# A change to a kernel

A Trainium2 kernel in raw Bass. Each change is traced through the code before it is run; then its result is given, and at the end why.

## The inputs

From the reference program:

~~~python
D_MODEL = 1024
BATCH = 1
SEQ = 512
DEPTH = 2
GRID_W = 64
CTX_LEN = 256
HEAD_DIM = 64
ROPE_THETA = 10000.0
Q_BLOCK = 128
RMS_EPS = 1e-6
H_A = 8
NOPE_A = 64
ROPE_A = 32
V_A = 64
Q_LORA = 384
KV_LORA = 256
H_B = 8
KV_B = 2
G_B = H_B // KV_B
AB_IN = Q_LORA + KV_LORA + ROPE_A + H_B * HEAD_DIM + 2 * KV_B * HEAD_DIM
AB_OUT = H_A * V_A + H_B * HEAD_DIM
H_C = 16
WIN_R = 8
WIN_C = 16
C_WIDTH = H_C * HEAD_DIM
N_GROUPS = 4
EXPERTS_PER_GROUP = 8
N_EXPERTS = N_GROUPS * EXPERTS_PER_GROUP
TOP_K = 2
D_EXPERT = 512
MOE_BLOCK = 128
N_EVEN = (DEPTH + 1) // 2
N_ODD = DEPTH // 2
RET_HEADS = 4
RET_HEAD_DIM = 128
RET_CHUNK = 128
DSA_HEADS = 8
DSA_HEAD_DIM = 64
DSA_PATTERNS = ((128, 1), (512, 4), (2048, 16))
DSA_BLOCK = 128
T5_BUCKETS = 32
T5_MAX_DIST = 2048
MLSTM_HEADS = 4
MLSTM_HEAD_DIM = 256
MLSTM_CHUNK = 128
MLSTM_CONV = 4
D_FF = 2816
FFN_CONV = 3
LN_EPS = 1e-5
DEEPNORM_ALPHA = (2.0 * DEPTH) ** 0.25
DEEPNORM_BETA = (8.0 * DEPTH) ** -0.25
N_ODD_2 = DEPTH // 2
def setup_inputs(seed=0):
    out = dict(first_inputs(seed))
    for name, value in second_inputs(seed + 1).items():
        if name != "x":
            out[name + "_2"] = value
    return out
def setup_inputs(seed=0):
    import zlib
    import numpy as np
    out = dict(_drawn_inputs(seed))
    spreads = {}
    factors = {'norm_mix': 2.919,
     'mla_q_norm': 5.634,
     'mla_kv_norm': 3.095,
     'gqa_q_norm': 6.619,
     'gqa_k_norm': 6.248,
     'na_rpb': 8.0,
     'moe_b_rg': 8.0,
     'moe_b_re': 4.073,
     'rel_bias_2': 6.45,
     'odd_conv_w_2': 5.348,
     'ffn_conv_b_2': 8.0}
    for name, (base, spread) in spreads.items():
        noise = np.random.default_rng([zlib.crc32(name.encode()), seed]).standard_normal(out[name].shape)
        drawn = base * np.exp(spread * noise) if base else spread * noise
        out[name] = __import__('jax').numpy.asarray(drawn.astype(out[name].dtype))
    for name, factor in factors.items():
        out[name] = (out[name] * factor).astype(out[name].dtype)
    return out
~~~

## The kernel

This version passes the check below. Parts that the changes do not touch are left out, as marked.

~~~python
import math
from contextlib import ExitStack
import numpy as np
import concourse.bass as bass
from concourse import mybir
F32 = mybir.dt.float32
F32R = mybir.dt.float32r
I32 = mybir.dt.int32
ACT = mybir.ActivationFunctionType
ALU = mybir.AluOpType
AX = mybir.AxisListType
PART = 128
BANK = 512
D = 1024
DC = D // PART
CTX, SEQ = 256, 512
TOK = CTX + SEQ
CTX_T, SEQ_T, TOK_T = CTX // PART, SEQ // PART, TOK // PART
# ... lines 19 to 21 left out
ROWS = SEQ // GRID_W
H_A, NOPE_A, ROPE_A, V_A, Q_LORA, KV_LORA = 8, 64, 32, 64, 384, 256
QK_A = NOPE_A + ROPE_A
H_B, KV_B, HEAD = 8, 2, 64
# ... lines 26 to 28 left out
QUERY_COLS = WIN_C
# ... lines 30 to 32 left out
N_GROUPS, PER_GROUP, N_EXPERTS, D_EXPERT = 4, 8, 32, 512
EC = D_EXPERT // PART
SLOTS, SMALL = 64, 32
RET_H, RET_D = 4, 128
# ... lines 37 to 41 left out
FC = D_FF // PART
# ... lines 43 to 46 left out
QUADS, PAIR = PART // QUAD, 2 * QUAD
NORM_GK = H_B // 2
NORM_CQ, NORM_CKV = NORM_GK + 1, NORM_GK + 2
# ... lines 50 to 59 left out
    at = {}
    for b, entries in enumerate(PARAM_BLOCKS):
        r = 0
        for name, rows in entries:
# ... lines 64 to 144 left out
class NormJob:
    def __init__(self, n, src, dst, gain, bias, size, by_column=False):
        self.n, self.src, self.dst, self.gain, self.bias, self.inv_n, self.by_column = n, src, dst, gain, bias, 1.0 / size, by_column
class Load:
    def __init__(self, slot, source, ring, after):
        self.slot, self.source, self.ring, self.after = slot, source, ring, after
class Ready:
    def __init__(self, ahead):
        self.ahead, self.ring, self.after = ahead, None, None
class Product:
    def __init__(self, operands, shape, take, load, engine, finish):
        self.operands, self.shape, self.take, self.load, self.engine, self.finish = operands, shape, take, load, engine, finish
class Ahead:
    def __init__(self, P, pieces, into=None):
        if into is None:
            P.ahead_loads += len(pieces)
        self.pieces, self.into = pieces, P.ahead_in if into is None else into
        self.arrived = 16 * (P.ahead_loads if into is None else len(pieces))
# ... lines 163 to 167 left out
class FirstSlab:
    PARTS = 2
    def __init__(self, nc, P, first, tiles, sem):
        self.nc, self.P, self.first = nc, P, first
        self.hi, self.lo = tiles
        self.rounded, self.split = sem("first_rounded"), sem("first_split")
        self.made = False
# ... lines 175 to 188 left out
class Link:
    def __init__(self, eng, sem):
        self.eng, self.sem, self.n = eng, sem, 0
# ... lines 192 to 195 left out
def scope(nc, ctx, tag):
    sems = []
    def release():
        for s in sems:
            nc.gpsimd.sem_clear(s)
            nc.release_semaphore(s)
    ctx.callback(release)
    def sb(name, shape, dt=F32):
        return ctx.enter_context(nc.sbuf_tensor(f"{tag}_{name}", shape, dt))
    def ps(name, shape):
        return ctx.enter_context(nc.psum_tensor(f"{tag}_{name}", shape, F32))
    def sem(name):
        sems.append(nc.alloc_semaphore(f"{tag}_{name}"))
        return sems[-1]
    return sb, ps, sem
def load_stage(nc, A, K, P, ada):
    with ExitStack() as ctx:
        sb, ps, sem = scope(nc, ctx, "load")
        tokens = sb("tokens", [PART, TOK_T, D])
        rows = sb("rows", [PART, len(PARAM_BLOCKS), PART])
        turned = [ps(f"turned{n}", [PART, 4, PART]) for n in range(4)]
# ... lines 217 to 225 left out
            for name, tile in (("ident", P.ident), ("ones", P.ones), ("pick", P.pick)):
# ... lines 227 to 306 left out
class Conditioning:
    GROUP = 4 * BANK
    GROUPS = DEPTH * 6 * D // (4 * BANK)
    def __init__(self, nc, A, P):
        self.nc, self.A, self.P = nc, A, P
        self.used, self.copied, self.turned, self.biased, self.scaled = (
            nc.alloc_semaphore("ada_" + n) for n in ("used", "copied", "turned", "biased", "scaled"))
        self.slot, self.into, self.arrival, self.reuses = {}, {}, {}, {}
    def place(self, tag, slots, units):
        into = [self.nc.alloc_semaphore(f"ada_{tag}{n}") for n in range(len(slots))]
# ... lines 317 to 321 left out
        self.banks = ExitStack()
        self.rows = sb("rows", [PART, BANK])
# ... lines 324 to 334 left out
    def multiply(self, pe, u):
        g, c = divmod(u, DC)
        pe.wait_ge(self.into[u], self.arrival[u])
        if c == 0 and g >= 2:
            pe.wait_ge(self.copied, g - 1)
        for q in range(4):
            self.nc.tensor.matmul(self.acc[g % 2][q * QUAD:(q + 1) * QUAD, :], self.P.cond[:, c, :],
                                  self.slot[u][:, q * BANK:(q + 1) * BANK], start=c == 0, stop=c == DC - 1).then_inc(self.used, 1)
    def copy(self, act, g):
        act.wait_ge(self.used, 4 * DC * (g + 1))
        if g >= 1:
            act.wait_ge(self.turned, g)
        self.nc.scalar.activation(self.rows[:], self.acc[g % 2][:], ACT.Copy).then_inc(self.copied, 1)
# ... lines 348 to 354 left out
    def bias(self, dve, g):
        l, part = divmod(g, 3)
        P, V, n = self.P, self.nc.vector, self.GROUP // PART
        at = P.col["b_ada"] + g * n
# ... lines 359 to 363 left out
        if part != 1:
            which, name, sc = ((0, "norm_mix", 1), None, (1, "norm_ffn", 4))[part]
# ... lines 366 to 369 left out
class Beside:
    def __init__(self, ada, fetched, units, done):
        self.ada, self.fetched, self.units, self.done = ada, fetched, units, done
# ... lines 373 to 386 left out
class FirstGroup:
    def __init__(self, nc, P, ada, sem):
        self.nc, self.P, self.ada, self.gained = nc, P, ada, sem
# ... lines 390 to 395 left out
    def vector(self, dve):
        P = self.P
        at = P.col["gqa_q_norm"]
        self.nc.vector.tensor_scalar(P.gq_gain[:], P.cols[:, at:at + 1], HEAD ** -0.5, None, ALU.mult).then_inc(self.gained, 1)
        self.ada.bias(dve, 0)
        dve.wait_ge(self.ada.scaled, 1)
class QuadRows:
    def __init__(self, nc, n):
        self.nc, self.m = nc, n // QUADS
# ... lines 405 to 408 left out
    def spread(self, out, pick, rows, into):
        for h in range(2):
            group = slice(h * PAIR, (h + 1) * PAIR)
            for i in range(2):
                last = self.nc.tensor.matmul(out[:, h, i * self.m:(i + 1) * self.m], pick[group, i, :], rows[group, :], start=True, stop=True)
# ... lines 414 to 420 stand in the diff
        quads = [QuadRows(nc, j.n) for j in jobs]
        at = np.cumsum([0] + [j.n // QUADS for j in jobs]).tolist()
        cols = [slice(a, b) for a, b in zip(at, at[1:])]
        squares = [squares_in[:, :, 0:j.n] if squares_in is not None and n == len(jobs) - 1 else sb(f"squares{n}", [PART, C, j.n])
                   for n, j in enumerate(jobs)]
        root = sb("root", [PART, n_tok // QUADS])
        total = ps("total", [PART, BANK])
        spread = ps("spread", [PART, 2, BANK])
        by_half = [spread[:, :, 2 * a:2 * b] for a, b in zip(at, at[1:])]
# ... lines 430 to 434 left out
        summed, rooted, inverted, root_spread = sem("summed"), sem("rooted"), sem("inverted"), sem("root_spread")
        scaled, shifted = sem("scaled"), sem("shifted")
# ... lines 437 to 454 left out
        def _(act):
            for n, j in enumerate(jobs):
                for c, src in enumerate(j.src):
                    if on_dve[c]:
                        continue
                    if center:
                        act.wait_ge(centered, n * C + c + 1)
                    nc.scalar.activation(squares[n][:, c, :], j.dst[c] if center else src, ACT.Square).then_inc(by_act, 1)
            act.wait_ge(summed, 1)
# ... lines 464 to 469 stand in the diff
                        act.wait_ge(scaled, n * C + c + 1)
                        src = dst
                        if j.by_column:
                            src = squares[n][:, c, :].rearrange("p (a j m) -> p a j m", a=ROWS, m=QUERY_COLS)
                            dst = dst.rearrange("p (j a m) -> p a j m", a=ROWS, m=QUERY_COLS)
                        nc.scalar.activation(dst, src, ACT.Identity, bias=j.bias[c]).then_inc(shifted, 1)
# ... lines 476 to 479 left out
        def _(pe):
            if center:
# ... lines 482 to 486 left out
                for n in steps:
                    quads[n].spread(mean_by_half[n], P.pick, mean_rows[:, cols[n]], mean_out)
            for n, j in enumerate(jobs):
                for c in range(C):
                    if on_dve[c]:
                        pe.wait_ge(by_dve, n * n_dve + on_dve[:c].count(True) + 1)
# ... lines 493 to 502 stand in the diff
                for n in steps:
                    beside.tensor(pe, n)
        @block.vector
        def _(dve):
            V = nc.vector
            if center:
                dve.wait_ge(mean_ready, 1)
                V.tensor_scalar(mean_rows[:], mean[:, 0:n_tok // QUADS], -inv_n, None, ALU.mult).then_inc(mean_taken, 1)
                dve.wait_ge(mean_out, 2 * len(jobs))
                for n, j in enumerate(jobs):
                    for c, src in enumerate(j.src):
                        V.tensor_tensor(halves(j.dst[c]), halves(src), mean_by_half[n], ALU.add).then_inc(centered, 1)
            for n, j in enumerate(jobs):
# ... lines 516 to 521 stand in the diff
                dve.wait_ge(by_act, n_act * len(jobs))
# ... lines 523 to 528 stand in the diff
                                           ALU.mult, ALU.mult).then_inc(scaled, 1)
            if beside is not None:
                for n in steps:
                    beside.vector(dve, n)
class LatNorm:
    def __init__(self, nc, P, gain, bias, eps, center):
        self.nc, self.P, self.gain, self.bias, self.eps, self.center = nc, P, gain, bias, eps, center
        self.quads, self.m = QuadRows(nc, SEQ), SEQ // QUADS
        self.x = [P.x[:, c, LAT] for c in range(DC)]
        self.squares = [P.h[:, c, 0:SEQ] for c in range(DC)]
        self.root, self.mean_rows = (P.h[:, n, SEQ:SEQ + self.m] for n in range(2))
        self.on_dve = [not center and c % 3 == 1 for c in range(DC)]
    def place(self, sem, single, pair):
        self.total, self.spread = single[:, 0:self.m], pair[:, :, 0:2 * self.m]
        self.table_loaded, self.mean_ready, self.mean_taken, self.mean_out, self.centered = (
            sem("norm_" + n) for n in ("table_loaded", "mean_ready", "mean_taken", "mean_out", "centered"))
        self.by_act, self.by_dve, self.summed, self.rooted, self.inverted, self.root_spread = (
            sem("norm_" + n) for n in ("by_act", "by_dve", "summed", "rooted", "inverted", "root_spread"))
        self.scaled, self.shifted = sem("norm_scaled"), sem("norm_shifted")
# ... lines 548 to 565 left out
    def scalar(self, act):
        eps = self.P.eps[:, self.eps:self.eps + 1]
# ... lines 568 to 576 left out
        self.nc.scalar.activation(self.root, self.total, ACT.Sqrt, scale=1.0 / D, bias=eps).then_inc(self.rooted, 1)
    def vector(self, dve):
        V = self.nc.vector
# ... lines 580 to 592 left out
    def scale(self, dve, c):
        x = halves(self.x[c])
        self.nc.vector.scalar_tensor_tensor(x, x, self.gain(c), self.spread, ALU.mult, ALU.mult).then_inc(self.scaled, 1)
# ... lines 596 to 604 left out
    def shift(self, act, c, split):
        if self.bias is not None:
            act.wait_ge(split, c + 1)
            self.nc.scalar.activation(self.x[c], self.x[c], ACT.Identity, bias=self.bias(c)).then_inc(self.shifted, 1)
NORM_LAG = 2
def latent_norm_stage(nc, P, K, tag, parts, eps, ahead, beside):
    n_tok, RING = TOK, 3
    m = n_tok // QUADS
    with ExitStack() as ctx:
        sb, ps, sem = scope(nc, ctx, tag)
# ... lines 615 to 619 left out
        spread = [ps(f"spread{n}", [PART, 2, BANK]) for n in range(2)]
        consts_in, pick_in, by_act, by_dve, added = sem("consts_in"), sem("pick_in"), sem("by_act"), sem("by_dve"), sem("added")
        rooted, inverted, spread_ready, scaled = sem("rooted"), sem("inverted"), sem("spread_ready"), sem("scaled")
# ... lines 623 to 669 left out
def modulate_jobs(P, l, which, spans, by_column=False):
    return [NormJob(
        n=t.stop - t.start,
        src=[P.x[:, c, t] for c in range(DC)],
        dst=[P.h[:, c, t] for c in range(DC)],
        gain=[P.scale[:, l, which, c, w:w + 1] for c in range(DC)],
        bias=[P.mod[:, l, 3 * which * DC + c, w:w + 1] for c in range(DC)],
        size=D,
        by_column=by_column and t == LAT,
    ) for t, w in spans]
# ... lines 680 to 684 left out
class SplitProduct:
    def __init__(self, slab, operands, shape, take, engine=None, finish=None):
        self.slab, self.operands, self.shape, self.take, self.engine, self.finish = slab, operands, shape, take, engine, finish
def split_stage(nc, P, tag, x, slabs, products, first, engines=("act", "dve"), banks=8, beside=None, slab=None, later=None, norm=None, lead=1, then=None):
    n_x = x.shape[-1]
    with ExitStack() as ctx:
        sb, ps, sem = scope(nc, ctx, tag)
# ... lines 692 to 694 left out
        bank = [ps(f"bank{b}", [PART, BANK]) for b in range(banks)]
# ... lines 696 to 698 left out
        ready, step, finished = sem("ready"), sem("step"), sem("finished")
        taken = {e: sem(f"taken_{e}") for e in engines}
# ... lines 701 to 742 left out
        def _(pe):
# ... lines 744 to 777 left out
            for n, p in enumerate(products):
# ... lines 779 to 785 left out
                parts = parts_of(p)
# ... lines 787 to 879 left out
def half_slabs(P, w, first=0):
# ... lines 881 to 887 left out
def feature_slab(nc, products, slab, dst, spans, scale=None, func=None):
# ... lines 889 to 899 left out
def product_stage(nc, P, tag, loads, products, engines=("act", "dve"), banks=8, ahead=None, beside=None):
    with ExitStack() as ctx:
        sb, ps, sem = scope(nc, ctx, tag)
        bank = [ps(f"bank{b}", [PART, BANK]) for b in range(banks)]
        rings = sorted({ld.ring for ld in loads if ld.ring is not None})
        loaded = {r: sem(f"loaded{r}") for r in rings}
        ready = sem("ready")
        taken = {e: sem(f"taken_{e}") for e in engines}
# ... lines 908 to 973 left out
def copy_to(nc, dst, scale=None):
# ... lines 975 to 995 left out
def product(operands, shape, take, load=0, engine=None, finish=None):
# ... lines 997 to 1002 left out
    def __init__(self, P, K, kinds, sb, into):
        self.swap = {"swap_" + n: sb("swap_" + n, list(K["swap_" + n].shape)) for n in kinds}
        self.table = {"rope_" + n: sb("rope_" + n, [PART, 2, SEQ]) for n in kinds}
        Ahead.__init__(self, P, [(t[:], K[n]) for n, t in (self.swap | self.table).items()], into)
def rope_stage(nc, P, tag, tables, items, spread, beside, distances):
    with ExitStack() as ctx:
        sb, ps, sem = scope(nc, ctx, tag)
        swap, table = tables.swap, tables.table
        turned = [ps(f"turned{n}", [PART, BANK]) for n in range(2)]
        by_cos = [sb(f"by_cos{n}", [PART, BANK]) for n in range(2)]
        by_sin = [sb(f"by_sin{n}", [PART, BANK]) for n in range(2)]
        swapped, parts, rotated, copied = sem("swapped"), sem("parts"), sem("rotated"), sem("copied")
# ... lines 1015 to 1054 left out
    def __init__(self, q, k, v, keys, at, first, out, bias=None, wide=0, tables=None):
        self.q, self.k, self.v, self.keys, self.at, self.first, self.out = q, k, v, keys, at, first, out
        self.bias, self.wide, self.tables = bias, wide, tables
        self.chunks = keys // PART
def grouped(tiles, make, out):
    return [make(t, t == 0, out if t == tiles - 1 else None) for t in range(tiles)]
def attention_stage(nc, P, tag, turns, ahead=None, tables=None, store=None, also=None, windows=None, rows=None):
    PIECE = 4
    N = len(turns)
    most = max(t.keys for t in turns)
    banks = -(-most // BANK)
    biased = turns[0].bias is not None
    LEAD = 2 if biased and banks == 1 else 1
    RING = LEAD + banks
    pieces = [-(-2 * t.chunks // PIECE) for t in turns]
    before = [sum(pieces[:k]) for k in range(N + 1)]
    group = [sum(t.first for t in turns[:k + 1]) - 1 for k in range(N)]
# ... lines 1072 to 1075 left out
    with ExitStack() as ctx:
        sb, ps, sem = scope(nc, ctx, tag)
# ... lines 1078 to 1083 left out
        turned = [ps(f"turned{n}", [PART, PIECE, PART]) for n in range(RING)]
# ... lines 1085 to 1158 left out
        def _(act):
            def exponent(k, s):
# ... lines 1161 to 1164 left out
                src = (raised if biased else scores)[k % LEAD][s]
# ... lines 1166 to 1249 left out
def latent_mixer(nc, A, K, P, first, ahead, ada):
    with ExitStack() as ctx:
        sb, _, _ = scope(nc, ctx, "l0")
# ... lines 1253 to 1256 left out
        QC, KVC = Q_LORA // PART, KV_LORA // PART
# ... lines 1258 to 1260 left out
        spans = wide(TOK)
        with ExitStack() as wide_in:
# ... lines 1263 to 1279 left out
            early, late = units[0:2], units[2:]
# ... lines 1281 to 1289 left out
        with ExitStack() as low:
# ... lines 1291 to 1301 left out
            parts = [(NORM_CQ, cq[:, c, :], col("mla_q_norm")(c)) for c in range(QC)]
# ... lines 1303 to 1307 left out
            tables = RopeTables(P, K, ("a", "b"), lambda *a: up.enter_context(nc.sbuf_tensor("rope_" + a[0], a[1], F32)), sem("tables_in"))
# ... lines 1309 to 1333 left out
            spread = [(kr[NOPE_A:QK_A, :], ka[NOPE_A:QK_A, h, :]) for h in range(H_A)]
# ... lines 1335 to 1337 left out
        P.o = P.h
# ... lines 1339 to 1351 left out
        sb, _, sem = scope(nc, ctx, "l0w")
# ... lines 1353 to 1362 left out
def out_stage(nc, P, tag, slabs, o, spans, take, first, then=None):
    products = []
    for j in range(DC):
        slab, at = divmod(j * PART, HALF_SLAB)
# ... lines 1367 to 1369 left out
    split_stage(nc, P, tag, o, slabs, products, first, engines=("dve",), then=then)
FIXED = 2
PIECES, WIDE_PIECES = 6, 4
PIECE = 4 * D_EXPERT
class Visit:
    def __init__(self, rank, number, small):
        self.rank, self.number, self.small = rank, number, small
class ExpertPlan:
    RING = 18
    OWN = 13
    def __init__(self, n_tok):
        last = N_EXPERTS - FIXED
# ... lines 1382 to 1392 left out
        ranks = list(range(last, N_EXPERTS))
# ... lines 1394 to 1423 left out
        self.at = {piece: n for n, piece in enumerate(self.order)}
        self.slot, self.nth, self.after = [], [], []
# ... lines 1426 to 1435 left out
class ExpertWeights:
    def __init__(self, nc, A, P, l, plan, sb, sem):
        self.nc, self.A, self.l, self.plan = nc, A, l, plan
        self.raw = [sb(f"raw{n}", [PART, PIECE])[:] for n in range(plan.OWN - 1)]
        self.raw += [P.h[:].rearrange("p c n -> p (c n)")[:, n * PIECE:(n + 1) * PIECE] for n in range(3)]
        self.raw += [P.ahead[:].rearrange("p c n -> p (c n)")[:, n * PIECE:(n + 1) * PIECE] for n in range(2)]
        self.late = sb("late", [PART, PIECE])[:]
        self.raw.append(self.late)
        self.raw_in = [sem(f"raw_in{n}") for n in range(plan.RING)]
# ... lines 1445 to 1459 left out
class RouteInputs:
    LOGITS = N_GROUPS + N_EXPERTS
    def __init__(self, A, K, l, plan, weights, sb, sem):
        self.A, self.K, self.l, self.plan, self.weights = A, K, l, plan, weights
        self.w_route = sb("w_route", [PART, DC, self.LOGITS])
        self.b_route = sb("b_route", [PART, self.LOGITS])
        self.earlier, self.count, self.slot = (sb(n, [PART, PART]) for n in ("earlier", "count", "slot"))
        self.token, self.tie, self.number = sb("token", [PART, TOK_T]), sb("tie", [PART, N_EXPERTS]), sb("number", [PART, 1])
        self.half_row, self.quarter_row = sb("half_row", [PART, plan.main]), sb("quarter_row", [PART, plan.main])
        self.w_in, self.consts_in = sem("w_in"), sem("consts_in")
        self.n_consts = 16 * 10
    def start(self, sp):
        sp.dma_start(self.w_route[:, :, 0:N_GROUPS], rows_of(self.A["moe_w_rg"][self.l])).then_inc(self.w_in, 16)
        sp.dma_start(self.w_route[:, :, N_GROUPS:], rows_of(self.A["moe_w_re"][self.l])).then_inc(self.w_in, 16)
        sp.dma_start(self.b_route[:, 0:N_GROUPS], self.A["moe_b_rg"][self.l:self.l + 1, :].to_broadcast([PART, N_GROUPS])).then_inc(self.consts_in, 16)
        sp.dma_start(self.b_route[:, N_GROUPS:], self.A["moe_b_re"][self.l:self.l + 1, :].to_broadcast([PART, N_EXPERTS])).then_inc(self.consts_in, 16)
        for name, t in (("earlier", self.earlier), ("count", self.count), ("slot", self.slot), ("token", self.token),
                        ("tie", self.tie), ("number", self.number)):
            sp.dma_start(t[:], self.K[name]).then_inc(self.consts_in, 16)
        for name, t in (("half_row", self.half_row), ("quarter_row", self.quarter_row)):
# ... lines 1480 to 1485 stand in the diff
    plan = ExpertPlan(n_tok)
    EXTRA, BLOCKS, MAIN, N = plan.extra, plan.blocks, plan.main, plan.count
    AHEAD, LAST = FIXED * PIECES, N_EXPERTS - FIXED
    PAIRS = -(-N // 2)
# ... lines 1490 to 1496 stand in the diff
        slot_token = sb("slot_token", [PART, BLOCKS], I32)
        row_of = sb("row_of", [PART, NT, 2], I32)
        weight = sb("weight", [PART, NT, 2])
# ... lines 1500 to 1507 left out
        def gather(rows, tokens, into):
            nc.gpsimd.indirect_dma_start(rows, None, P.h_dram[0:n_tok, :], bass.IndirectOffsetOnAxis(ap=tokens, axis=0),
                                         bounds_check=n_tok - 1, oob_is_err=False).then_inc(into, 16)
# ... lines 1511 to 1516 left out
        def half(s):
            return slice(s % 2 * SLOTS, s % 2 * SLOTS + slots(s))
        def slots(s):
            return SMALL if plan.visits[s].small else SLOTS
        def gathers_until(m):
# ... lines 1522 to 1528 stand in the diff
            HIDDEN, COLUMNS = DC * PART, EC * SLOTS
            feats0, hidden0 = sb("feats0", [PART, DC * PART]), sb("hidden0", [PART, D_EXPERT])
            second = sb("second", [PART, HIDDEN + D_EXPERT])
            outputs = sb("outputs", [PART, 2 * (COLUMNS + BANK)])
            feats = [t.rearrange("p (c n) -> p c n", c=DC) for t in (feats0[:], second[:, 0:HIDDEN])]
            hidden = [hidden0[:], second[:, HIDDEN:]]
            columns = [outputs[:, n * COLUMNS:(n + 1) * COLUMNS].rearrange("p (c n) -> p c n", c=EC) for n in range(2)]
            result = [outputs[:, 2 * COLUMNS + n * BANK:2 * COLUMNS + (n + 1) * BANK] for n in range(2)]
            feats_ps = ps("feats_ps", [PART, DC, PART])
# ... lines 1538 to 1545 stand in the diff
            def turn_rows(n):
                by_chunk = rows_in[n][:].rearrange("t (c p) -> t c p", c=DC)
                for c in range(DC):
                    last = nc.tensor.transpose(feats_ps[:, c, :], by_chunk[:, c, :], P.ident[:])
# ... lines 1550 to 1601 left out
            RING, HALF = 3, DC // 2
# ... lines 1603 to 1613 left out
            def passing(name):
                passed_by.append(nc.alloc_semaphore(f"{tag}r_{name}"))
                return passed_by[-1]
            def release_passed():
                for p in passed_by:
# ... lines 1619 to 1626 stand in the diff
                size = math.prod(shape)
                flat = tile[:, at:at + size]
                if len(shape) == 1:
                    return flat, at + size
# ... lines 1631 to 1642 stand in the diff
            extra_of, at = carve(outputs, at, N_EXPERTS)
            passed, at = carve(outputs, at, 2 * NT, plan.most - 1)
            match, at = carve(outputs, at, N_EXPERTS)
            match = match[0:N_EXPERTS, :]
            token_in_block, _ = carve(outputs, 0, 2, NT, BLOCKS)
            chosen, at = carve(second, 0, 2, NT, N_EXPERTS)
# ... lines 1649 to 1651 left out
            slot_hot, _ = carve(second, 0, 2, NT, PART)
            ended, _ = carve(second, 0, EXTRA, N_EXPERTS)
            larger, _ = carve(feats0, 0, N_EXPERTS, N_EXPERTS)
            filled, at = carve(hidden0, 0, N_EXPERTS, plan.most)
            key, at = carve(hidden0, at, N_EXPERTS)
            place_of, at = carve(hidden0, at, N_EXPERTS)
# ... lines 1658 to 1665 stand in the diff
            extras_known = sem("extras_known")
            top = sb("top", [PART, 3, NT])
            index = sb("index", [PART, 3, NT])
# ... lines 1669 to 1672 left out
            rank, turn, place, block_of, own, room_of, past_of, over, scaled = (
# ... lines 1674 to 1728 left out
            def _(pool):
# ... lines 1730 to 1768 left out
                with pool.Fori(0, EXTRA) as i:
                    with pool.If(extras > i):
                        nc.gpsimd.tensor_copy(token_now[:], slot_token[0:SLOTS, bass.ds(i + MAIN, 1)]).then_inc(x_index, 1)
# ... lines 1772 to 1780 left out
                for t in range(NT):
                    if t >= RING:
                        pool.wait_ge(mix_ready, t - RING + 1)
                    for j in range(2):
                        nc.gpsimd.indirect_dma_start(picked[t % RING][j], None, P.y_dram[0:BLOCKS * SLOTS, :],
# ... lines 1786 to 1808 stand in the diff
                        last = nc.tensor.transpose(turned[t % 2][:, c * PART:(c + 1) * PART], P.h[:, c, at:at + PART], P.ident[:])
                    last.then_inc(turned_ready, 1)
                for t in range(IN_AHEAD):
                    row(t)
                pe.wait_ge(chosen_ready, 1)
                pe.wait_ge(inputs.consts_in, inputs.n_consts)
# ... lines 1815 to 1839 left out
                def rows(m):
                    pe.wait_ge(gathered[m % 2], 16 * gathers_until(m))
                    pe.wait_ge(feats_taken, m)
                    turn_rows(m % 2).then_inc(feats_ready, 1)
# ... lines 1844 to 1904 left out
            def _(act):
                def row(t):
                    act.wait_ge(turned_ready, t + 1)
                    if t > IN_AHEAD:
                        act.wait_ge(rows_zeroed, 2)
                    nc.scalar.activation(row_places[t].rearrange("t (c p) -> t c p", c=DC), turned[t % 2].rearrange("t (p c) -> t c p", c=DC),
# ... lines 1911 to 1918 stand in the diff
                nc.scalar.activation(group_exp[:], group_exp[:], ACT.Exp).then_inc(group_expd, 1)
                for t in range(2, IN_AHEAD):
                    row(t)
# ... lines 1922 to 1925 left out
                def take_feats(m):
                    act.wait_ge(feats_ready, m + 1)
                    nc.scalar.activation(feats[m % 2][:], feats_ps[:], ACT.Copy).then_inc(feats_taken, 1)
                def take_columns(s):
                    act.wait_ge(columns_ready, s + 1)
                    if plan.visits[s].small:
                        for part, rows in enumerate((LOW, HIGH)):
                            nc.scalar.activation(columns[s % 2][rows, :, FEW], columns_ps[LOW, :, part * SMALL:(part + 1) * SMALL],
                                                 ACT.Copy).then_inc(columns_taken, 1)
                    else:
                        nc.scalar.activation(columns[s % 2][:], columns_ps[:], ACT.Copy).then_inc(columns_taken, 1)
# ... lines 1937 to 1962 left out
                with act.Fori(0, EXTRA) as i:
                    with act.If(extras > i):
# ... lines 1965 to 1969 left out
                        nc.scalar.activation(columns[0][:], columns_ps[:], ACT.Copy).then_inc(x_act, 1)
                        act.wait_ge(x_result, i + 1)
                        nc.scalar.activation(hidden[1], result_ps[0][:], ACT.Copy).then_inc(x_act, 1)
                for t in range(NT):
# ... lines 1974 to 1976 left out
                    nc.scalar.activation(mixed[t % 2], picked[t % RING][0], ACT.Identity, scale=weight[:, t, 0:1]).then_inc(mix_halved, 1)
            @block.vector
            def _(dve):
# ... lines 1980 to 1984 left out
                def first_largest(values, n, m, hot):
                    numbers = count[:, 0:n].unsqueeze(1).to_broadcast([PART, NT, n])
                    tmp = work[:, 0, :, 0:n]
                    link(V.tensor_reduce(top[:, m, :], values, AX.X, ALU.max))
                    link(V.tensor_tensor(tmp, values, over_last(top[:, m, :], n), ALU.not_equal))
# ... lines 1990 to 2003 stand in the diff
                link(V.tensor_scalar(group_hot[:], group_hot[:], -1.0, -MASKED, ALU.add, ALU.mult))
                link(V.tensor_tensor(open_e[:].rearrange("p t (g e) -> p t g e", g=N_GROUPS),
                                     experts.rearrange("p t (g e) -> p t g e", g=N_GROUPS),
                                     group_hot[:].unsqueeze(3).to_broadcast([PART, NT, N_GROUPS, PER_GROUP]), ALU.add))
# ... lines 2008 to 2138 left out
class WindowRows:
    LAST, PER = GRID_W - 1, 16
    def __init__(self, nc, A, K, P, sb, sem):
        self.nc, self.A, self.K, self.P = nc, A, K, P
        self.n_rows = H_C * REL_R // 2
        self.biases = sb("window_biases", [self.n_rows, 2, 2 * GRID_W - 1])
        self.outside = sb("window_outside", [self.n_rows, GRID_W, GRID_W])
        self.made = [sb(f"window_made{n}", [self.n_rows, self.PER, KEY_COLS]) for n in range(2)]
        self.cleared, self.ins, self.ready = sem("window_cleared"), sem("window_ins"), sem("window_ready")
        self.stored = [sem(f"window_stored{n}") for n in range(2)]
    def fetch(self, sp):
        sp.wait_ge(self.cleared, 1)
        at = self.LAST - REL_C // 2
# ... lines 2152 to 2169 left out
        P, R = self.P, self.n_rows
# ... lines 2171 to 2177 left out
class WindowTables:
    FIRST = 4
    def __init__(self, P, sb, sem):
        self.P = P
        self.first = sb("first", [PART, COLUMN_TILES, self.FIRST, WIN_R * KEY_COLS])
        self.rest = None
        self.first_in = sem("first_in")
        self.rest_in = [sem(f"rest_in{j}") for j in range(COLUMN_TILES)]
    def read(self, sp, table, heads, into):
        rows = self.P.w_dram.rearrange("w a (h r) c -> w h a r c", r=REL_R)
# ... lines 2188 to 2204 left out
class WindowValues:
    def __init__(self, nc, K, v, mixed, ends, sb, sem):
        self.nc, self.K, self.v, self.mixed, self.ends = nc, K, v, mixed, ends
        self.sides = sb("sides", [PART, 2])
        self.sides_in, self.left_ready, self.ready = sem("sides_in"), sem("left_ready"), sem("values_ready")
        self.made = 0
# ... lines 2211 to 2219 left out
        V, slab = self.nc.vector, self.ends.index(n)
# ... lines 2221 to 2229 left out
def neighbourhood_attention(nc, P, tag, q, k, values, tables, ahead):
    N = H_C // 2 * COLUMN_TILES
    CHUNKS = (CTX + WIN_R * KEY_COLS) // PART
    KEYS = CHUNKS * PART
    RING = 3
    with ExitStack() as ctx:
        sb, ps, sem = scope(nc, ctx, tag)
# ... lines 2237 to 2241 left out
        turned = [ps(f"turned{n}", [PART, CHUNKS, PART]) for n in range(RING)]
# ... lines 2243 to 2365 left out
        sb, _, sem = scope(nc, ctx, "na")
# ... lines 2367 to 2389 left out
        sb, _, sem = scope(nc, ctx, "na_tab")
# ... lines 2391 to 2409 left out
    at = P.col["norm_final"]
# ... lines 2411 to 2417 left out
class Distances:
    SPAN = SEQ + PART
    def __init__(self, nc, A, K, P, sb):
        self.nc, self.A, self.K, self.P = nc, A, K, P
        self.rows = sb("distance_rows", [DSA_H, self.SPAN])
# ... lines 2423 to 2425 left out
        self.ins, self.ready, self.made = sem("distance_ins"), sem("distance_ready"), sem("distance_made")
# ... lines 2427 to 2439 left out
        P = self.P
# ... lines 2441 to 2443 left out
class Retention:
    STEPS = (((0, 0),), ((1, 0), (3, 3 * PART)), ((2, 0),))
    VALUES, SCORES, HEADS = 2 * RET_H, 3 * RET_H, 2
    def __init__(self, nc, K, P, sb, ps, sem, q, k, v, g, y, decay):
        self.nc, self.K, self.P, self.q, self.k, self.v, self.g, self.y, self.decay = nc, K, P, q, k, v, g, y, decay
# ... lines 2449 to 2455 left out
        self.bank = [self.pair[:, n, :] for n in range(2)]
        self.acc, self.norm = ps("side_acc", [PART, BANK]), ps("side_norm", [PART, BANK])
        self.tables_in, self.decay_in = sem("tables_in"), sem("decay_in")
        self.swapped, self.turned, self.rotated = sem("swapped"), sem("turned"), sem("rotated")
        self.summed, self.centered = sem("summed"), sem("centered")
        self.scored, self.weighed, self.acc_ready, self.y_taken, self.squared = (
            sem(n) for n in ("r_scored", "weighed", "acc_ready", "y_taken", "squared"))
        self.totalled, self.rooted, self.inverted, self.spread, self.scaled, self.gated = (
            sem(n) for n in ("totalled", "rooted", "inverted", "spread", "scaled", "gated"))
# ... lines 2465 to 2482 left out
        at = self.step_of(n, self.SCORES)
# ... lines 2484 to 2494 left out
        at = self.step_of(n, self.SCORES + 2)
# ... lines 2496 to 2522 left out
        V, j = self.nc.vector, n - 3
# ... lines 2524 to 2534 left out
        group, at = divmod(n - self.VALUES - SEQ_T, SEQ_T)
# ... lines 2536 to 2545 left out
        at = self.step_of(n, self.SCORES + 1)
# ... lines 2547 to 2598 left out
class DistanceTables:
    def __init__(self, P, sem, table):
        self.P, self.table = P, table
        self.table_in = [sem(f"table_in{i}") for i in range(DSA_H // 2)]
    def read(self, sp, heads):
        SPAN = Distances.SPAN
# ... lines 2605 to 2609 left out
        sb, _, _ = scope(nc, ctx, "even")
# ... lines 2611 to 2625 left out
        _, _, sem = scope(nc, ctx, "even_d")
# ... lines 2627 to 2647 left out
        at = P.col["odd_conv_w_2"] + (ML_CONV - 1 - back) * n_chunks + c
# ... lines 2649 to 2658 left out
    def __init__(self, nc, A, K, ident, sb, ps, sem, rows, key_log, minus_top, floor):
        self.nc, self.A, self.K, self.ident = nc, A, K, ident
        self.key_log, self.minus_top, self.floor = key_log, minus_top, floor
        (self.raw_i, self.raw_f, self.log_f, self.minus, self.low, self.tail, self.run, self.u, self.g, self.f_g,
         self.ones, self.row) = (rows[:, n, :] for n in range(12))
        self.bias_i, self.bias_f = sb("bias_i", [ML_H, 1]), sb("bias_f", [ML_H, 1])
        self.pair = ps("spread", [PART, 2, BANK])
        self.spread = [self.pair[:, n, :] for n in range(2)]
        self.turned = self.spread[0][:, 0:SEQ_T * ML_H].rearrange("p (t h) -> p t h", h=ML_H)
        (self.ins, self.step, self.tail_ready, self.tail_done, self.gates_ready, self.turned_ready, self.spread_ready,
         self.taken_u, self.taken_top, self.taken_floor) = (sem(n) for n in (
             "ins", "gate_step", "tail_ready", "tail_done", "gates_ready", "turned_ready", "spread_ready", "taken_u", "taken_top", "taken_floor"))
# ... lines 2671 to 2949 left out
            def multiply(s):
                for n, out in enumerate((gate_ps, up_ps)):
                    for k, (lhs_t, rhs) in enumerate(operands(s, n)):
                        last = nc.tensor.matmul(out[s][:], lhs_t, rhs, start=k == 0, stop=k == 3 * DC - 1)
                last.then_inc(acc_ready, 1)
# ... lines 2955 to 3137 left out
    def __init__(self, col):
        self.col = col
# ... lines 3140 to 3238 left out
~~~

## The check

Each version is built for the chip and then run in the instruction-level simulator with its race detector on. The run must end, and the outputs must be finite and agree with the reference within bounds. A version can fail by a data race, a semaphore race, a deadlock, NaN or inf, wrong values, a read of memory that it has not written, or a refusal by the build. The simulator fills memory that was never written with NaN and refuses most reads of bytes that still belong to an earlier tile.

## Change 1, to the kernel above

~~~diff
--- before.py
+++ after.py
@@ -414,7 +414,7 @@
             last.then_inc(into, 1)
 def halves(x):
     return x.rearrange("p (h m) -> p h m", h=2)
-def norm_stage(nc, P, tag, jobs, eps, center=False, ahead=None, beside=None, group=None, squares_in=None, slab=None):
+def norm_stage(nc, P, tag, jobs, eps, center=False, ahead=None, beside=None, group=None, squares_in=None, slab=None, logits=None):
     C, n_tok = DC, sum(j.n for j in jobs)
     with ExitStack() as ctx:
         sb, ps, sem = scope(nc, ctx, tag)
@@ -464,6 +464,8 @@
             nc.scalar.activation(root[:], total[:, 0:n_tok // QUADS], ACT.Sqrt, scale=inv_n, bias=P.eps[:, eps:eps + 1]).then_inc(rooted, 1)
             if group is not None:
                 group.scalar(act)
+            if logits is not None:
+                logits.copy(act, jobs)
             for n, j in enumerate(jobs):
                 if j.bias is not None:
                     for c, dst in enumerate(j.dst):
@@ -493,10 +495,15 @@
                     else:
                         pe.wait_ge(by_act, n * n_act + on_dve[:c].count(False) + 1)
                     last = quads[n].add(total[:, cols[n]], P.ones[:, 0:QUAD], squares[n][:, c, :], c == 0, c == C - 1)
-            last.then_inc(summed, 1)
+                    if n == len(jobs) - 1 and c == C - 1:
+                        last.then_inc(summed, 1)
+                    if logits is not None and n == len(jobs) - 1:
+                        logits.multiply(pe, c, jobs)
             pe.wait_ge(inverted, 1)
             for n in steps:
                 quads[n].spread(by_half[n], P.pick, root[:, cols[n]], root_spread)
+            if logits is not None:
+                logits.shift(pe)
             if group is not None:
                 group.tensor(pe)
             if beside is not None:
@@ -516,6 +523,8 @@
                 for c, src in enumerate(j.src):
                     if on_dve[c]:
                         V.tensor_tensor(squares[n][:, c, :], src, src, ALU.mult).then_inc(by_dve, 1)
+            if logits is not None:
+                logits.fold(dve)
             dve.wait_ge(rooted, 1)
             V.reciprocal(root[:], root[:]).then_inc(inverted, 1)
             if center:
@@ -523,6 +532,8 @@
             dve.wait_ge(root_spread, 2 * len(jobs))
             if group is not None:
                 group.vector(dve)
+            if logits is not None:
+                logits.scale(dve, spread[:, :, 0:2 * at[-1]])
             for n, j in enumerate(jobs):
                 for c, src in enumerate(j.src):
                     V.scalar_tensor_tensor(halves(squares[n][:, c, :] if j.by_column else j.dst[c]), halves(j.dst[c] if center else src), j.gain[c], by_half[n],
@@ -1480,6 +1491,53 @@
             sp.dma_start(t[:], self.K[name][:, 0:self.plan.main]).then_inc(self.consts_in, 16)
         for n in range(FIXED * PIECES):
             self.weights.fetch(sp, n, self.plan.order[n][0] - N_EXPERTS + FIXED)
+class EarlyLogits:
+    TURN = 64
+    def __init__(self, nc, P, l, inputs, which, sb, banks, scaled, sem):
+        self.nc, self.P, self.l, self.inputs, self.which = nc, P, l, inputs, which
+        self.N, self.W = scaled.shape[-1], RouteInputs.LOGITS
+        self.banks, self.scaled = banks, scaled
+        self.offsets = banks[0][:, BANK - 2 * self.W:].rearrange("p (w n) -> p w n", w=2)
+        self.gained, self.shifted = (sb(n, [PART, 2, DC, self.W]) for n in ("route_gained", "route_shifted"))
+        self.folded, self.ready, self.copied, self.offset_ready, self.taken = (
+            sem(n) for n in ("route_folded", "route_ready", "route_copied", "route_offset", "route_scaled"))
+    def rows(self, h):
+        return slice(h * self.TURN, h * self.TURN + self.W)
+    def fold(self, dve):
+        P, w_route = self.P, self.inputs.w_route
+        dve.wait_ge(self.inputs.w_in, 2 * 16)
+        for w in self.which:
+            for out, by in ((self.gained, P.scale[:, self.l, 1, :, w]), (self.shifted, P.mod[:, self.l, 3 * DC:4 * DC, w])):
+                self.nc.vector.tensor_tensor(out[:, w], w_route[:], by.unsqueeze(2).to_broadcast([PART, DC, self.W]), ALU.mult).then_inc(self.folded, 1)
+    def multiply(self, pe, c, jobs):
+        if c == 0:
+            pe.wait_ge(self.folded, 2 * len(self.which))
+        for bank, j, w in zip(self.banks, jobs, self.which):
+            n = j.n // 2
+            for h in range(2):
+                last = self.nc.tensor.matmul(bank[self.rows(h), 0:n], self.gained[:, w, c, :], j.src[c][:, h * n:(h + 1) * n],
+                                             start=c == 0, stop=c == DC - 1)
+        if c == DC - 1:
+            last.then_inc(self.ready, 1)
+    def shift(self, pe):
+        for w in self.which:
+            for c in range(DC):
+                last = self.nc.tensor.matmul(self.offsets[:, w, :], self.P.ones[:], self.shifted[:, w, c, :], start=c == 0, stop=c == DC - 1)
+        last.then_inc(self.offset_ready, 1)
+    def scale(self, dve, by_half):
+        dve.wait_ge(self.copied, 2 * len(self.which))
+        for h in range(2):
+            rows = self.rows(h)
+            self.nc.vector.tensor_tensor(self.scaled[rows, :], self.scaled[rows, :], by_half[rows, h, :], ALU.mult).then_inc(self.taken, 1)
+    def copy(self, act, jobs):
+        act.wait_ge(self.ready, 1)
+        at = 0
+        for bank, j in zip(self.banks, jobs):
+            n = j.n // 2
+            for h in range(2):
+                rows = self.rows(h)
+                self.nc.scalar.activation(self.scaled[rows, at:at + n], bank[rows, 0:n], ACT.Copy).then_inc(self.copied, 1)
+            at += n
 def expert_stage(nc, A, K, P, l, first_tok, spans):
     n_tok = TOK - first_tok
     NT = n_tok // PART
@@ -1490,7 +1548,8 @@
     LOGITS = RouteInputs.LOGITS
     tag = f"moe{l}"
     with ExitStack() as ctx:
-        sb, _, sem = scope(nc, ctx, tag)
+        sb, ps, sem = scope(nc, ctx, tag)
+        route_bank, columns_bank = ps("route", [PART, BANK]), ps("columns_ps", [PART, BANK])
         weights = ExpertWeights(nc, A, P, l, plan, sb, sem)
         inputs = RouteInputs(A, K, l, plan, weights, sb, sem)
         raw = weights.raw
@@ -1522,7 +1581,14 @@
             return sum(len(visits_of(n)) for n in range(m % 2, m + 1, 2) if n)
         def chosen_expert(rank):
             return rank - LAST if rank >= LAST else nc.sync.value_load(order[rank:rank + 1, 0:1], min_val=0, max_val=N_EXPERTS - 1)
-        norm_stage(nc, P, f"ffn{l}", modulate_jobs(P, l, 1, spans), 0, ahead=inputs, squares_in=P.ahead)
+        IN_AHEAD = 4
+        h_rows = P.ahead[:].rearrange("p (n a) b -> p n (a b)", n=IN_AHEAD)
+        part_tok = n_tok // 2
+        logits_t = h_rows[:, IN_AHEAD - 1, 0:part_tok]
+        with ExitStack() as early:
+            sb, _, sem = scope(nc, early, tag + "l")
+            early_logits = EarlyLogits(nc, P, l, inputs, [w for _, w in spans], sb, (columns_bank, route_bank)[-len(spans):], logits_t, sem)
+            norm_stage(nc, P, f"ffn{l}", modulate_jobs(P, l, 1, spans), 0, ahead=inputs, squares_in=P.ahead, logits=early_logits)
         with ExitStack() as ctx:
             sb, ps, sem = scope(nc, ctx, tag + "b")
             LOW, HIGH = slice(0, SLOTS), slice(SLOTS, PART)
@@ -1538,8 +1604,8 @@
             both_wide = ps("wide_ps", [PART, 2 * D_EXPERT])
             wide_ps = [both_wide[:, n * D_EXPERT:(n + 1) * D_EXPERT] for n in range(2)]
             result_ps = [ps(f"result_ps{n}", [PART, BANK]) for n in range(2)]
-            slot_ps = ps("slot_ps", [PART, BANK])[:, 0:BLOCKS]
-            columns_ps = ps("columns_ps", [PART, EC, SLOTS])
+            slot_ps = route_bank[:, 0:BLOCKS]
+            columns_ps = columns_bank[:, 0:EC * SLOTS].rearrange("p (c n) -> p c n", c=EC)
             used, feats_ready, feats_taken = sem("used"), sem("feats_ready"), sem("feats_taken")
             silu_ready, hidden_ready = sem("silu_ready"), sem("hidden_ready")
             columns_ready, columns_taken, result_copied = sem("columns_ready"), sem("columns_taken"), sem("result_copied")
@@ -1619,8 +1685,6 @@
                     nc.release_semaphore(p)
             ctx.callback(release_passed)
             w_route, b_route, earlier, count, token = inputs.w_route, inputs.b_route, inputs.earlier, inputs.count, inputs.token
-            IN_AHEAD = 4
-            h_rows = P.ahead[:].rearrange("p (n a) b -> p n (a b)", n=IN_AHEAD)
             row_places = [*(h_rows[:, n, :] for n in range(IN_AHEAD)), weights.late[:, D:2 * D], rows_in[1][:]][:NT]
             turned = [feats_ps[:].rearrange("p c n -> p (c n)"), both_wide[:]]
             def carve(tile, at, *shape):
@@ -1631,12 +1695,8 @@
                 if len(shape) == 2:
                     return flat.rearrange("p (a b) -> p a b", a=shape[0]), at + size
                 return flat.rearrange("p (a b c) -> p a b c", a=shape[0], b=shape[1]), at + size
-            TURN = 64
-            part_tok = n_tok // 2
-            logits_t_ps = turned[0][:, 0:part_tok]
             logits_ps = [turned[1][:, h * BANK:h * BANK + NT // 2 * LOGITS].rearrange("p (t n) -> p t n", t=NT // 2) for h in range(2)]
-            logits_t, at = carve(outputs, 0, part_tok)
-            ranks, at = carve(outputs, at, NT, N_EXPERTS)
+            ranks, at = carve(outputs, 0, NT, N_EXPERTS)
             before, at = carve(outputs, at, NT + 1, N_EXPERTS)
             logits, at = carve(outputs, at, NT, LOGITS)
             needed, at = carve(outputs, at, N_EXPERTS)
@@ -1658,8 +1718,10 @@
             room, at = carve(hidden0, at, N_EXPERTS)
             past, at = carve(hidden0, at, N_EXPERTS)
             first_hot, _ = carve(weights.late, 0, NT * FIXED, SLOTS)
-            logits_t_ready, logits_t_act, logits_t_dve, logits_taken = (
-                passing(n) for n in ("logits_t_ready", "logits_t_act", "logits_t_dve", "logits_taken"))
+            offsets_ready, logits_taken = passing("offsets_ready"), passing("logits_taken")
+            offsets = sb("offsets", [PART, 2, LOGITS])
+            in_half = [[(0, 1, h, 1), (1, 2, 2 + 2 * h, 0)] if n_tok == TOK else [(0, 2, 2 * h, 0)] for h in range(2)]
+            n_parts = sum(len(parts) for parts in in_half)
             rank_ps, count_ps = (bank[:, 0:NT * N_EXPERTS].rearrange("p (t n) -> p t n", n=N_EXPERTS) for bank in result_ps)
             first_place = sb("first_place", [PART, NT, FIXED])
             first_made = passing("first_made")
@@ -1786,23 +1848,15 @@
                                                      bass.IndirectOffsetOnAxis(ap=row_of[:, t, j:j + 1], axis=0)).then_inc(picked_in[t % RING], 16)
             @block.tensor
             def _(pe):
-                pe.wait_ge(inputs.w_in, 2 * 16)
-                for c in range(DC):
-                    for h in range(2):
-                        at = first_tok + h * part_tok
-                        last = nc.tensor.matmul(logits_t_ps[h * TURN:h * TURN + LOGITS, :], w_route[:, c, :], P.h[:, c, at:at + part_tok],
-                                                start=c == 0, stop=c == DC - 1)
-                last.then_inc(logits_t_ready, 1)
-                for h, taken in enumerate((logits_t_act, logits_t_dve)):
-                    pe.wait_ge(taken, 1)
-                    rows = slice(h * TURN, h * TURN + LOGITS)
-                    for t in range(NT // 2):
-                        last = nc.tensor.transpose(logits_ps[h][:, t, :], logits_t[rows, t * PART:(t + 1) * PART], P.ident[rows, rows])
+                for h in range(2):
+                    rows = early_logits.rows(h)
+                    for i in range(NT // 2):
+                        last = nc.tensor.transpose(logits_ps[h][:, i, :], logits_t[rows, i * PART:(i + 1) * PART], P.ident[rows, rows])
                     last.then_inc(logits_ready, 1)
                 def row(t):
                     at = first_tok + t * PART
                     if t == 1:
-                        pe.wait_ge(logits_taken, 2)
+                        pe.wait_ge(logits_taken, n_parts)
                     if t >= 2:
                         pe.wait_ge(rows_act, t - 1)
                     for c in range(DC):
@@ -1911,8 +1965,6 @@
                                          ACT.Copy).then_inc(rows_act, 1)
                     act.wait_ge(rows_act, t + 1)
                     act.dma_start(P.h_dram[t * PART:(t + 1) * PART, :], row_places[t]).then_inc(rows_out[t], 16)
-                act.wait_ge(logits_t_ready, 1)
-                nc.scalar.activation(logits_t[0:LOGITS, :], logits_t_ps[0:LOGITS, :], ACT.Copy).then_inc(logits_t_act, 1)
                 row(0)
                 row(1)
                 act.wait_ge(group_ready, 1)
@@ -1990,14 +2042,15 @@
                     link(V.scalar_tensor_tensor(tmp, tmp, float(PART), numbers, ALU.mult, ALU.add))
                     link(V.tensor_reduce(index[:, m, :], tmp, AX.X, ALU.min))
                     link(V.tensor_tensor(hot, numbers, over_last(index[:, m, :], n), ALU.is_equal))
-                dve.wait_ge(logits_t_ready, 1)
-                V.tensor_copy(logits_t[TURN:TURN + LOGITS, :], logits_t_ps[TURN:TURN + LOGITS, :]).then_inc(logits_t_dve, 1)
                 dve.wait_ge(inputs.consts_in, inputs.n_consts)
+                V.tensor_tensor(offsets[:], early_logits.offsets, b_route[:].unsqueeze(1).to_broadcast([PART, 2, LOGITS]), ALU.add).then_inc(offsets_ready, 1)
+                dve.wait_ge(offsets_ready, 1)
                 for h in range(2):
                     dve.wait_ge(logits_ready, h + 1)
-                    V.tensor_tensor(logits[:, h * (NT // 2):(h + 1) * (NT // 2)], logits_ps[h],
-                                    b_route[:].unsqueeze(1).to_broadcast([PART, NT // 2, LOGITS]), ALU.add).then_inc(logits_taken, 1)
-                dve.wait_ge(logits_taken, 2)
+                    for i, n, t, w in in_half[h]:
+                        V.tensor_tensor(logits[:, t:t + n], logits_ps[h][:, i:i + n, :],
+                                        offsets[:, w:w + 1, :].to_broadcast([PART, n, LOGITS]), ALU.add).then_inc(logits_taken, 1)
+                dve.wait_ge(logits_taken, n_parts)
                 groups, experts = logits[:, :, 0:N_GROUPS], logits[:, :, N_GROUPS:]
                 first_largest(groups, N_GROUPS, 2, group_hot[:])
                 V.tensor_tensor(group_exp[:], groups, over_last(top[:, 2, :], N_GROUPS), ALU.subtract).then_inc(group_ready, 1)
~~~

### Trace

1. The hunks in order.
- `norm_stage` gains `logits=None`.
- ACT: `logits.copy` after the Sqrt.
- PE: `summed` moves onto the last `add`; `logits.multiply` runs per chunk of the last job; `logits.shift` follows the spreads.
- DVE: `logits.fold` before the `rooted` wait; `logits.scale` after `root_spread`, reading `spread`.
- `EarlyLogits`: PSUM `banks`, `offsets`; SBUF `gained`, `shifted`, `scaled`; five semaphores.
- `route_bank`, `columns_bank` at the outer scope; `logits_t` moves into `P.ahead`; `slot_ps`, `columns_ps` become views.
- `logits_t_ps` and the `logits_t` carve go; `ranks` starts at 0; `offsets`, `in_half`, `n_parts` arrive.
- Router matmuls and both copies go; `logits_taken` waits use `n_parts`.

2. Shapes. W = 36. Layer with context: jobs of 256 and 512 tokens, `part_tok` = 384, banks `(columns_bank, route_bank)`. Job 0 writes `columns_bank[rows, 0:128]`, job 1 `route_bank[rows, 0:256]`. `offsets` is `banks[0][:, 440:512]`. Latent only: one job, `route_bank[rows, 0:256]`, offsets 440:512 of the same bank, disjoint columns. `rows(0)` = 0:36, `rows(1)` = 64:100; output starts 0 and 64 are quadrant-aligned.

3. Do the two groups in one bank clear each other's bits? The Trainium skill, "PSUM — Partial Sum Buffer", states that a start clears bits over the bank on the written quadrants only. h=0 touches quadrants 0-1, h=1 quadrants 2-3, so c=0's two starts are independent. `shift` starts over all four quadrants but is issued after every `multiply`, and matmuls complete in program order; data stays. w=0 ends its eight matmuls before w=1 starts. Accumulation holds.

4. Does `shift` (PE write into `banks[0]`) collide with `copy` (ACT read of the same bank)? `copy` waits `ready` = 1 and reads `bank[rows, 0:n]`, raising `copied` to 4 (or 2). PE runs `wait_ge(inverted, 1)`, the spreads, then `shift`, with no wait on `copied`. Chain: ACT Sqrt → `rooted` → DVE reciprocal → `inverted` → PE spread → `shift`. The copies come after the Sqrt on ACT, so this chain does not cover them. DVE's `wait_ge(self.copied, ...)` in `scale` orders only DVE. PE writes columns 440:512 on all quadrants of `banks[0]` while ACT may be reading columns 0:128 (or 0:256) of that bank. The same page says different addresses in one bank and quadrant still collide between two engines, and a PE write against an ACT read is among the measured pairs. Nothing printed orders them. Timing makes overlap plausible too: four copies start after the Sqrt, while reciprocal plus a few spread matmuls take a similar span. Finding: an unordered same-bank pair.

5. `logits_t` inside `P.ahead`. `ExpertWeights` cuts two pieces of 2048 from `P.ahead`, and `h_rows` holds four rows of D = 1024, so it is 4096 wide, [8, 512] per partition. `h_rows[:, 3, 0:384]` is flat 3072:3456, chunk 6 of `squares_in`, columns 0:384. Writers of `squares[-1][:, 6]`: ACT Square (c=6, 6 % 3 = 0 if the `on_dve` rule matches the printed one in `LatNorm`; the line here is left out). Reader: PE `add` at c=6. `copy` waits `ready`, attached to the last multiply at c=7, later than that `add` in PE order, and that `add` waited on `by_act`/`by_dve`. The overwrite is ordered. `by_column` is False for these jobs, so the scaling does not rewrite `squares`.

6. `scale`. It waits `copied` = 2·len(which), then multiplies `scaled[rows, 0:384]` by `spread[rows, h, 0:2*at[-1]]`; at[-1] = 192, so 384 wide. `by_half[n]` is `spread[:, :, 2a:2b]`: job 0 columns 0:128, job 1 128:384, half h holding tokens h·n/2 onward. `copy` places job 0 at 0:128, job 1 at 128:384 with the same half. The layouts agree. `root_spread` = 2·jobs precedes the read. One PSUM input, SBUF input and output both on `rows`: legal. `taken` is never waited on in the printed lines; the later transposes rely on the block end of `norm_stage`, which is left out.

7. Deadlock? DVE: squares, `fold` (waits `w_in` = 32, fetched through `ahead=inputs`), then `rooted`. PE at last job c=0 waits `folded` = 4 (or 2), which needs only DVE squares and the DMA. Later `add`s wait `by_act`, which precede ACT's `summed` wait. ACT `copy` waits `ready`, given before PE waits `inverted`. DVE `scale` waits `copied`; ACT's shifts wait `scaled` after `copy`. With `group` None here, no cycle forms. `summed` is incremented once, at n last, c=7.

8. `fold` operands. `out[:, w]` is [128, 8, 36]; `P.scale[:, l, 1, :, w]` and `P.mod[:, l, 24:32, w]` match the gain and bias of `modulate_jobs` with which=1. Both SBUF inputs start at partition 0. `shift` reads `shifted` after the `folded` wait on PE. Algebra: logits = rinv·Σ(w·gain·x) + Σ w·bias + b_route, equal to the old product on h.

9. `offsets` in the second block. DVE reads `early_logits.offsets` as [128, 2, 36]. With latent only, `which` holds one value, and `shift` writes only `offsets[:, w]`; the other 36 columns of `route_bank` are written by nothing in this stage. Context layer: `in_half` gives w=1 for i=0 (tile h, context) and w=0 for latent tiles 2+2h, 3+2h, so latent is w=0 and columns 476:512 are unwritten in the latent-only layer. They hold earlier contents or NaN, and `offsets[:, 1]` is never used. A read of stale memory is possible there, but it lies in layer 1's expert stage, after step 4's pair in layer 0.

10. Token order. h=0 columns: context 0:128 (tile 0), latent 0:256 (tiles 2, 3); h=1: tiles 1, 4, 5. `in_half` matches. `n_parts` = 4 or 2 equals the increments.

11. `row(3)` overwrites `logits_t`: ACT waits `turned_ready` = 4, raised after the logit transposes in PE order. The read of `offsets` precedes `logits_taken`, which PE waits at t=1, before later writes to `columns_ps` or `slot_ps`; DVE waited `offsets_ready` first. Closed.

12. PSUM count. Norm stage: 2 + `total` 1 + `spread` 2 = 5, plus `mean` if allocated. Second block: two banks moved outward, total unchanged. `gained` and `shifted` add 2 × 2304 bytes, freed with `early`; the SBUF total cannot be formed.

13. Weighing. Values, counts and liveness hold. Two faults remain: the PE write of `shift` unordered against ACT's reads of `banks[0]`, present in the first expert stage on every schedule as a missing edge, and the stale half of `offsets`, met only in the later layer. The bank conflict comes first, so the forecast is a data race.

Verdict before the run: it fails with a data race (chance of passing: 30 in 100).

### Result

The version failed with a data race.

~~~text
PsumBankConflict: PSUM bank conflict (core 0): PE WRITE(moe0_columns_ps) and the earlier Activation READ(moe0_columns_ps) both use PSUM bank 1, partitions 0-31, and nothing orders them: the earlier instruction is Activation instruction #363 and engine PE is only synchronized with Activation instructions through #362.
Prior Instruction I-5950 : ACT Activation wait:S[moe0l_route_ready]>=1 out=[dt.float32@all_ahead_set+3072:[[4096, 36], [1, 128]]] in=[dt.float32@moe0_columns_ps_set:[[512, 36], [1, 128]], 0, 1, 0] func=ActivationFunctionType.Copy  update:S[moe0l_route_copied]++1
Current Instruction I-6110 :  PE Matmult out=[dt.float32@moe0_columns_ps_set+476:[[512, 128], [1, 36]]] in=[dt.float32@moe0l_route_shifted_set+288:[[576, 128], [1, 36]], dt.float32@all_ones_set:[[128, 128], [1, 128]]] start_tensor_calc=True stop_tensor_calc=False tile_size=(128, 128) tile_position=(0, 0) 
~~~

## Trying a fix

Step 4 found it: PE's `moe0_columns_ps_set+476` is `shift`'s first w=1 matmul; Activation #363 is `copy`'s first read, after #362. `shift` needs the wait on `copied` that `scale` has. Step 9's unwritten half of `offsets` gets mended too, by narrowing the later DVE add to `len(spans)`.

~~~diff
--- before.py
+++ after.py
@@ -1521,4 +1521,5 @@
             last.then_inc(self.ready, 1)
     def shift(self, pe):
+        pe.wait_ge(self.copied, 2 * len(self.which))
         for w in self.which:
             for c in range(DC):
@@ -2044,5 +2045,6 @@
                     link(V.tensor_tensor(hot, numbers, over_last(index[:, m, :], n), ALU.is_equal))
                 dve.wait_ge(inputs.consts_in, inputs.n_consts)
-                V.tensor_tensor(offsets[:], early_logits.offsets, b_route[:].unsqueeze(1).to_broadcast([PART, 2, LOGITS]), ALU.add).then_inc(offsets_ready, 1)
+                V.tensor_tensor(offsets[:, 0:len(spans)], early_logits.offsets[:, 0:len(spans)],
+                                b_route[:].unsqueeze(1).to_broadcast([PART, len(spans), LOGITS]), ALU.add).then_inc(offsets_ready, 1)
                 dve.wait_ge(offsets_ready, 1)
                 for h in range(2):
~~~

PE now writes the offsets only after all four copies, or two with one span. No cycle forms: `copy` waits for `ready` and follows the Sqrt, both before PE reaches `shift`. The one-span add reads only w=0, which `in_half` uses. Counts and space are unchanged. The remaining risk is a hidden fault in left-out lines, such as the block end that must order `offset_ready` and `taken`; passing looks likely. Chance of passing: 82 in 100.

The patched version passed the check.

The run confirms that the wait in `shift` closes the reported pair; the patched version was not run on a chip. It cures the fault. With two spans a count of 2 would do (not run), since only the first two copies read `banks[0]`; the patch also holds `shift` behind the two copies of `route_bank`. The `len(spans)` hunk removes the unwritten read; no run tested it alone.

## Why change 1 failed

The Trainium skill, "PSUM — Partial Sum Buffer", gives the rule: two engines on one bank and quadrant at once collide, even at different addresses. Before the change nothing wrote offsets beside the logits, and PE waited on `logits_t_act` and `logits_t_dve` before it wrote `turned[0]`, the tile of the logits, again. By that page a chip would be harmed when the two overlap: error status 1004 and mostly wrong values for the reader (not run).

The trace in hindsight. Step 4 decided it, and it holds. Step 3 has the order of the offsets reversed: in the first expert stage the context job comes first, so w=1 ends before w=0 starts; the accumulation holds either way. Step 9's w=1 for the context job agrees with the message. Steps 5 and 6 leaned on left-out lines (`on_dve`, the block end covering `taken`); the patched version keeps `taken` without a printed wait, which clears it for the simulator only. Step 9's fault, the read of the unwritten half of `offsets`, was never reached, so whether it alone fails is not known.

To carry over. When a change puts a new matmul output into a PSUM bank and quadrant that ACT or DVE still reads or writes, find an order, by one wait or a chain of waits, from the completion of that access to the matmul; disjoint columns in the same bank and quadrant give no protection, and a chain from an earlier instruction of that engine does not cover it.
